# A change to a kernel

A Trainium2 kernel in Tile. Each change is traced through the code before it is run; then its result is given, and at the end why.

## The inputs

From the reference program:

~~~python
D_MODEL = 1024
BATCH = 1
SEQ = 256
DEPTH = 2
BLOCK = 128
NORM_EPS = 1e-6
SWA_WINDOW = 128
SWA_HEADS = 4
SWA_KV_HEADS = 2
SWA_HEAD_DIM = 64
CONV_WIDTH = 256
CONV_K = 3
MLA_HEADS = 4
MLA_Q_RANK = 256
MLA_KV_RANK = 128
MLA_NOPE_DIM = 64
MLA_ROPE_DIM = 32
MLA_V_DIM = 64
ROPE_THETA = 10000.0
SB_HEADS = 4
SB_HEAD_DIM = 64
GROUP_WIDTH = 256
N_GROUPS = 4
D_MIX = GROUP_WIDTH * N_GROUPS
A_Q = SWA_HEADS * SWA_HEAD_DIM
A_KV = SWA_KV_HEADS * SWA_HEAD_DIM
SB_W = SB_HEADS * SB_HEAD_DIM
IN_SIZES = (A_Q, A_KV, A_KV,
            CONV_WIDTH, CONV_WIDTH, CONV_WIDTH,
            MLA_Q_RANK, MLA_KV_RANK, MLA_ROPE_DIM,
            SB_W, SB_W, SB_W,
            D_MIX)
D_IN = int(sum(IN_SIZES))
SPLIT_IDX = [int(v) for v in np.cumsum(IN_SIZES)[:-1]]
N_META = 16
DN_HEADS = 4
DN_DK = 128
DN_DV = 128
DN_KEY = DN_HEADS * DN_DK
DN_VAL = DN_HEADS * DN_DV
CONV_W = 4
CHUNK = 64
SA_HEADS = 8
SA_DH = 64
SA_W = SA_HEADS * SA_DH
IDX_HEADS = 8
IDX_DH = 64
K_MAX = 256
def setup_inputs(seed=0):
    out = dict(first_inputs(seed))
    for name, value in second_inputs(seed + 1).items():
        if name != "x":
            out[name + "_2"] = value
    return out
def setup_inputs(seed=0):
    import zlib
    import numpy as np
    out = dict(_drawn_inputs(seed))
    spreads = {}
    factors = {'attn_sinks': 2.828,
     'conv_b': 4.582,
     'mla_q_norm': 2.947,
     'dn_norm_g_2': 8.0,
     'b_grp_2': 8.0,
     'b_rtr_2': 7.144}
    for name, (base, spread) in spreads.items():
        noise = np.random.default_rng([zlib.crc32(name.encode()), seed]).standard_normal(out[name].shape)
        drawn = base * np.exp(spread * noise) if base else spread * noise
        out[name] = __import__('jax').numpy.asarray(drawn.astype(out[name].dtype))
    for name, factor in factors.items():
        out[name] = (out[name] * factor).astype(out[name].dtype)
    return out
~~~

## The kernel

This version passes the check below. Parts that the changes do not touch are left out, as marked.

~~~python
import numpy as np
import concourse.bass as bass
import concourse.tile as tile
from concourse import mybir
F = mybir.dt.float32
FR = mybir.dt.float32r
BF = mybir.dt.bfloat16
I32 = mybir.dt.int32
AF = mybir.ActivationFunctionType
OP = mybir.AluOpType
AX = mybir.AxisListType
PSUM = bass.MemoryType.PSUM
NEG = -1.0e30
D = 1024
TM1 = 256
CAP = 64
MAIN = 64
EPS = 1e-6
WARM0 = 20
ASIDE = ({0: (0,), 1: (), 2: ()}, {1: (), 2: ()})
EARLY = (0, 0), (0, 1)
RING2 = 13, 14
FIRSTW = 3
EXTRA = 6, 7
LATE = 12
PIECE = 512
WARM3 = (4, 4, 8), (4, 4, 24)
WARM2 = 24, 10, 10
WARM1 = 8
GORD = (1, 3, 2, 0)
SEQ = (1, "conv", 3, 2, 0)
PAIRS = [*range(0, 16), *range(32, 48), *range(16, 32), *range(48, 64)]
SWAP = [(i + 16) % 32 for i in range(32)]
# ... lines 34 to 45 left out
    same = (j // 64) == (i // 64)
# ... lines 47 to 68 left out
_C = _consts()
MASKS = ["lt", "causal_neg", "window_neg", "dn_a", "dn_l", "lev1", "lev2", "lev4", "lev8", "lev16", "lev32", "lev1t", "ident"]
FIRST = ["freq", "eps6", "one", "ident"]
# ... lines 72 to 75 left out
NFIRST = sum(_COFF[_k][1] for _k in FIRST)
CONST = np.concatenate([_C[_k] for _k in _COFF], 1)
CMASK = np.concatenate([_C[_k] for _k in MASKS], 1)
# ... lines 79 to 91 left out
TT = ((0, 16), (16, 144), (144, 272))
ALPHA = float((2.0 * 2) ** 0.25)
def _cols(w, idx):
    return w[:, idx].reshape(8, 128, len(idx)).transpose(1, 0, 2).reshape(128, -1)
# ... lines 96 to 174 left out
class K:
    def __init__(self, tc, ins, outs):
        self.tc, self.nc, self.ins, self.outs = tc, tc.nc, ins, outs
        self.flip = 0
        self.ring = 4
    def c(self, name):
        o, n = _COFF[name]
        return self.cst[:, o:o + n]
    def b(self, name):
        o = MASKS.index(name) * 128
        return self.mask[:, o:o + 128]
    def ps(self, tag="ps"):
        return self.pp.tile([128, 512], F, name=tag, tag=tag, bufs=4)
    def sb(self, pool):
        def make(shape, name, dt=F, tag=None, bufs=1):
            n = int(np.prod(shape[1:])) * (2 if dt == BF else 4) * bufs
            self.rec[tag or name] = max(n, self.rec.get(tag or name, 0))
            return pool.tile(shape, dt, name=name, tag=tag or name, bufs=bufs)
        self.rec = {}
        return make
    def evac(self, out, in_, eng=None):
        nc = self.nc
        if eng is None:
            self.flip ^= 1
            eng = "a" if self.flip else "v"
        if eng == "a":
            nc.scalar.copy(out, in_)
        else:
            nc.vector.tensor_copy(out, in_)
    def setup(self, ctx):
        nc, tc = self.nc, self.tc
        self.cp = ctx.enter_context(tc.tile_pool(name="const", bufs=1))
        self.wp = ctx.enter_context(tc.tile_pool(name="wring", bufs=1))
        self.rp = ctx.enter_context(tc.tile_pool(name="resid", bufs=1))
        x = [self.rp.tile([128, 1024], F, name=f"x{t}", tag=f"h{t + 1}") for t in range(2)]
        self.pp = ctx.enter_context(tc.tile_pool(name="psum", bufs=4, space=PSUM))
        self.cst = self.cp.tile([128, CONST.shape[1]], F, name="cst")
        self.pos_i = self.cp.tile([128, 2], I32, name="pos_i")
        self.vec1 = [self.cp.tile([128, V1N], F, name=f"vec1_{l}") for l in range(2)]
        self.vec2 = [self.cp.tile([128, V2N], F, name=f"vec2_{l}") for l in range(2)]
# ... lines 215 to 220 left out
        self.code, self.gate, self.rk = (self.cp.tile([128, 3, n], F, name=m) for m, n in (("rcode", 2), ("rgate", 2), ("rrk", 32)))
        self.nri = self.cp.tile([128, 1], I32, name="nri")
        self.h0 = self.rp.tile([128, 1024], F, name="h0", tag="h0")
        self.junk = self.cp.tile([128, 512], BF, name="junk")
        self.ident = self.c("ident")
        self.mask = self.cp.tile([128, CMASK.shape[1]], BF, name="mask")
        self.identb, self.causb, self.windb = self.b("ident"), self.b("causal_neg"), self.b("window_neg")
        self.pick = self.cp.tile([128, 15], FR, name="pick")
        onesr = self.cp.tile([128, 1], FR, name="onesr")
        self.oner, self.onesr = onesr, onesr.to_broadcast([128, 128])
        self.onesb = self.cp.tile([128, 128], BF, name="onesb")
        nc.vector.memset(self.onesb, 1.0)
        self.zerob = self.cp.tile([128, 128], BF, name="zerob")
        nc.vector.memset(self.zerob, 0.0)
        self.mhalf = self.cp.tile([128, 8], F, name="mhalf")
        nc.vector.memset(self.mhalf, -0.5)
        return x
    def warm(self, n):
        p = self.ps().rearrange("p (i c) -> p i c", i=4)
        for i in range(n):
            m = self.nc.tensor.matmul(p, self.zerob, self.zerob[:, None, :].to_broadcast([128, 4, 128]), start=True, stop=True)
            self.tc.keep_in_program_order(m)
    def late(self, raw):
        nc = self.nc
        nc.sync.dma_start(self.cst[:, NFIRST:], self.ins["cst"][:, NFIRST:])
        nc.sync.dma_start(self.vec1[1], self.ins["vec1"][1])
        nc.sync.dma_start(self.h0[:16], self.ins["meta"])
        for l in range(2):
            nc.sync.dma_start(self.vec2[l], self.ins["vec2"][l])
        nc.sync.dma_start(raw, self.ins["cmask"])
        nc.vector.tensor_copy(self.mask, raw)
        nc.vector.tensor_copy(self.oner, self.c("one"))
        nc.vector.memset(self.pick.bitcast(F), 0.0)
        nc.vector.memset(self.pick.bitcast(F)[:, 7:8], 1.0)
    def wtile(self, src, cols, k=8):
        w = self.wp.tile([128, 2048], F, name="w", tag="w", bufs=self.ring)
        self.nc.sync.dma_start(w[:, :k * cols], src)
        return w[:, :k * cols].rearrange("p (k c) -> p k c", k=k)
    def wsplit(self, sb, src, cols, k=8, tags=None, aside=0):
        nc = self.nc
        n = k * cols
        w = self.wp.tile([128, 2048], F, name="w", tag="w", bufs=self.ring)
# ... lines 263 to 278 left out
    def act_set(self, name):
        return self.tc.keep_in_program_order(self.nc.scalar.preload_act_table_set(name)).ins
    def rsqrt(self, out, in_, scale, eps, mul=1.0):
        nc = self.nc
        nc.scalar.activation(out, in_, AF.Ln, bias=self.c(eps)[:in_.shape[0]], scale=scale)
        nc.scalar.activation(out, out, AF.Exp, scale=-0.5)
    def rope_tables1(self, tmp):
        nc = self.nc
        self.cs1 = self.cp.tile([128, 2, 2, 16], F, name="cs1")
# ... lines 288 to 310 left out
    def block1(self, x):
        with self.tc.tile_pool(name="act1", bufs=1, reuse_waits="tile") as ap:
# ... lines 313 to 330 left out
    def sums1(self, sb, x, t):
        ss = sb([128, 2], "ss", bufs=2)
        for hf in range(2):
            self.nc.scalar.activation(sb([128, 512], "junkx", BF, tag="bc"), x[t][:, hf * 512:(hf + 1) * 512], AF.Square,
                                      accum_out=ss[:, hf:hf + 1])
        return ss
    def rs1(self, sb, ss, n=128, eps=EPS):
        nc = self.nc
        b = sb([128, 1], "rsb", bufs=3)[:n]
        nc.vector.tensor_scalar(b, ss[:n, 0:1], 1.0 / D, eps, op0=OP.mult, op1=OP.add)
        rs = sb([128, 1], "rs", bufs=3)[:n]
        nc.scalar.activation(rs, ss[:n, 1:2], AF.Ln, bias=b, scale=1.0 / D)
        self.rooted = nc.scalar.activation(rs, rs, AF.Exp, scale=-0.5)
        return rs
    def scale1(self, sb, x, t, first=False):
# ... lines 346 to 373 left out
    def layer1(self, l, x, sb):
# ... lines 375 to 378 left out
        V = lambda k, i=0: vec[:, V1OFF[k] + i:V1OFF[k] + i + 1]
# ... lines 380 to 386 left out
        def unit(u):
            i = units.index(u)
            for j, n in enumerate(units[:min(i + (2 if i < 14 else 4), len(units))]):
                if n in ready:
                    continue
                place = places.get(j, "AB"[j % 2])
                tags = {"sp": ("sp", "lz"), "h": ("hh", "hl")}.get(place, ("whi" + place, "wlo" + place))
                if n == "av":
                    ready[n] = self.wsplit(sb, self.ins["w1av"][l], 160, tags=tags)
                elif str(n)[0] == "o":
                    ready[n] = self.wsplit(sb, self.ins["w1out"][l, int(n[1])], 256, tags=tags)
                else:
                    ready[n] = self.wsplit(sb, self.ins["w1in"][l, n], 256, tags=tags)
            return ready[u]
        def fm(u, half, p=None):
            w = unit(u)
            p = self.ps("mm")[:, :256] if p is None else p
            c = slice(half * 128, half * 128 + 128)
            for j, (a, b) in enumerate(((w[0], hh), (w[0], hl), (w[1], hh))):
                for k in range(8):
                    nc.tensor.matmul(p, a[:, k, c], b[:, k], start=j == 0 and k == 0, stop=j == 2 and k == 7)
            return p
        def tm(u, t, n):
            w = unit(u)
            p = self.ps("mm")[:, :n]
            s = slice(t * 128, (t + 1) * 128)
            for j, (a, b) in enumerate(((hh, w[0]), (hl, w[0]), (hh, w[1]))):
                for k in range(8):
                    nc.tensor.matmul(p, a[:, k, s], b[:, k], start=j == 0 and k == 0, stop=j == 2 and k == 7)
            return p
# ... lines 417 to 460 left out
        def gate(g):
            p = self.ps("mm")
            for i in range(2):
                fm(9 + g, i, p[:, i * 256:(i + 1) * 256])
                if i:
                    self.silu(sg[:, 2 * g:2 * g + 2].rearrange("p i q -> p (i q)"), p, sb([128, 512], "ge"))
                yield
            here.add(("g", g))
# ... lines 469 to 485 left out
        yh, yl = sb([128, 8, 256], "yh", FR), sb([128, 8, 256], "yl", FR)
        def finish(g):
            s2 = k2("s2").rearrange("p (i q) -> p i q", i=2)
            nc.scalar.activation(s2, y[:, 2 * g:2 * g + 2], AF.Square)
            p = self.ps()
            for i in range(2):
                nc.tensor.matmul(p[:, :256], self.c("ones"), s2[:, i], start=i == 0, stop=i == 1)
            rg = sb([128, 256], "rg")
            self.rsqrt(rg, p[:, :256], 1.0 / 256, "eps6")
            for i in range(2):
                yy = y[:, 2 * g + i]
                nc.vector.scalar_tensor_tensor(yy, yy, V("ggrp", 2 * g + i), rg, op0=OP.mult, op1=OP.mult)
                nc.gpsimd.tensor_mul(yy, yy, sg[:, 2 * g + i])
            s = slice(2 * g, 2 * g + 2)
            nc.scalar.copy(yh[:, s], y[:, s])
            nc.vector.tensor_sub(yl[:, s], y[:, s], yh[:, s].bitcast(F))
        def wait(*names):
            while not all(n in here for n in names):
                yield
# ... lines 505 to 525 left out
        def softmax(t, ps, scale, sinks):
            P = (k4("P1") if t else k2("P0")).rearrange("p (h k) -> p h k", h=4)
# ... lines 528 to 576 left out
        def attend():
# ... lines 578 to 613 left out
            for i in range(2):
                H = slice(i, 4, 2)
# ... lines 616 to 652 left out
            for hp in range(2):
                H = slice(2 * hp, 2 * hp + 2)
# ... lines 655 to 682 left out
            def c_terms(h):
                r = slice(64 * (h % 2), 64 * (h % 2) + 64)
                return [(qn[r, h // 2], kn[r, h // 2]), (qr[r, h // 2], kr[r])]
# ... lines 686 to 705 left out
            def a_terms(h):
                r = slice(64 * (h // 2), 64 * (h // 2) + 64)
                return [(aq[r, h % 2], ak[r])]
# ... lines 709 to 716 left out
        def norms():
            for g in GORD:
                yield from wait(g, ("g", g))
                finish(g)
                yield
# ... lines 722 to 728 left out
        gm = self.wp.tile([128, 2048], F, name="gm", tag="w", bufs=self.ring) if l else None
# ... lines 730 to 734 left out
        def out(t, us, groups):
            for g in groups:
                for u in us:
                    hf = u // 2
                    if (t, hf) not in acc:
                        acc[t, hf] = self.ps("mm")
                    o = acc[t, hf][:, (u % 2) * 256:(u % 2 + 1) * 256]
                    w = unit(f"o{u}")
                    s = slice(t * 128, (t + 1) * 128)
                    for j, (a, b) in enumerate(((yh, w[0]), (yl, w[0]), (yh, w[1]))):
                        for k in (2 * g, 2 * g + 1):
                            nc.tensor.matmul(o, a[:, k, s], b[:, k], start=u % 2 == 0 and (g, j, k) == (GORD[0], 0, 2 * g),
                                             stop=u % 2 == 1 and (g, j, k) == (GORD[-1], 2, 2 * g + 1))
        def sums(t, hf, ss):
            p = acc[t, hf]
            nc.scalar.activation(self.junk, p, AF.Square, accum_out=ss[:, hf:hf + 1])
            nc.vector.tensor_mul(mx[t][:, hf * 512:(hf + 1) * 512], p, gpost[:, hf * 512:(hf + 1) * 512])
        def add(t, ss):
            rs = self.rs1(small, ss)
            for hf in range(2):
                c = slice(hf * 512, (hf + 1) * 512)
                nc.vector.scalar_tensor_tensor(x[t][:, c], mx[t][:, c], rs, x[t][:, c], op0=OP.mult, op1=OP.add)
# ... lines 757 to 775 left out
        def post():
            sums(1, 0, ssq[1])
            add(1, ssq[1])
        return post
    def silu(self, out, p, e):
        nc = self.nc
        nc.scalar.activation(e, p, AF.Exp, scale=-1.0)
        nc.scalar.activation(e, e, AF.Ln, bias=self.c("one")[:e.shape[0]])
        nc.scalar.activation(e, e, AF.Exp, scale=-1.0)
        nc.vector.tensor_mul(out, e, p)
    def rpow(self, out, in_, scale, eps):
        nc = self.nc
        n = in_.shape[0]
        nc.gpsimd.tensor_scalar(out, in_, scale, eps, op0=OP.mult, op1=OP.add)
        nc.gpsimd.tensor_tensor(out, out, self.mhalf[:n, :in_.shape[1]], op=OP.pow)
    def rows(self, dst, l, name):
        src = self.ins["rows2"]
        off = src.offset + (l * 4 + ROWS2.index(name)) * 1024
        self.nc.scalar.dma_start(dst, bass.AP(tensor=src.tensor, offset=off, ap=[[0, 128], [512, 2], [1, 512]]))
        return [dst[:, 0], dst[:, 1]]
    def turned(self, h, tiles):
        res = {}
        for t in tiles:
            n = TT[t][1] - TT[t][0]
            for q in range(2):
                p = res[t, q] = self.ps()
                for c in range(4):
                    self.nc.tensor.transpose(p[:, c * 128:c * 128 + n], h[t][:n, (4 * q + c) * 128:(4 * q + c + 1) * 128],
                                             self.ident[:n, :n])
        return res
    def transposed(self, dst, h, tiles, lo=None, eng=None, got=None):
        nc = self.nc
        for (t, q), p in (got or self.turned(h, tiles)).items():
            a, b = TT[t]
            v = p.rearrange("p (c n) -> p c n", c=4)[:, :, :b - a]
            o = dst[:, 4 * q:4 * q + 4, a:b]
            if lo is None:
                self.evac(o, v, eng)
            else:
                nc.scalar.copy(o, v)
                nc.vector.tensor_sub(lo[:, 4 * q:4 * q + 4, a:b], v, o.bitcast(F))
    def spreads(self, u, s, n, between=None):
        nc = self.nc
        nm, q = s[:n, 2:3], s[:, 3:5]
        nc.vector.tensor_scalar(nm, s[:n, 0:1], s[:n, 1:2], -1.0 / D, op0=OP.add, op1=OP.mult)
        for hf in range(2):
            nc.scalar.activation(self.junk[:n], u[hf][:n], AF.Square, bias=nm, accum_out=q[:n, hf:hf + 1])
        if between:
            between(nm)
        return nm, self.rs1(self.small, q, n, 1e-5)
# ... lines 826 to 828 left out
        def scale(o, v, n, nm, aside):
            for hf in range(2):
                if hf not in aside:
                    nc.vector.scalar_tensor_tensor(o[hf], v[hf], nm, g[hf][:n], op0=OP.add, op1=OP.mult)
# ... lines 833 to 848 left out
    def block2(self, l, h):
        from contextlib import ExitStack
        last = l == 1
        with ExitStack() as ctx:
            ap = ctx.enter_context(self.tc.tile_pool(name=f"act2_{l}", bufs=1, reuse_waits="tile"))
            h1 = self.attn2(l, h, ap, last)
        with ExitStack() as ctx:
            ap = ctx.enter_context(self.tc.tile_pool(name=f"moe_{l}", bufs=1, reuse_waits="tile"))
            post = self.moe(l, h1, ap, last)
        post()
        return h1
    def attn2(self, l, h, ap, last):
        nc = self.nc
        sb = self.sb(ap)
        for tag, w, bufs in (("d2", 512, 16), ("d2m", 64, 10), ("s272", 275, 12), ("P", 432, 2), ("PT", 384, 2), ("sv", 1536, 1),
                             ("bias1", 136, 1), ("bias2", 136, 1), ("ki", 272, 1), ("misc", 272, 1), ("sml", 48, 1), ("ex", 36, 1),
                             ("m8", 8, 4), ("whi0", 2048, 1), ("wlo0", 2048, 1), ("hh", 2176, 1),
                             ("yh", 1088, 1), ("oh", 1088, 1), ("ol", 1088, 1), ("qi", 1088, 1), ("whi1", 2048, 1),
                             ("wlo1", 2048, 1), ("hl", 2176, 1), ("zo", 2176, 1), ("skq", 2176, 1), ("qkv", 3264, 1)):
            sb([128, w], tag, bufs=bufs)
        vec = self.vec2[l]
        V = lambda k, i=0, n=1: vec[:, V2OFF[k] + i:V2OFF[k] + i + n]
# ... lines 871 to 880 left out
        def unit(name, g):
            i = units.index((name, g))
            for n, k in units[:min(i + 2, len(units))]:
                if (n, k) not in ready:
                    j = units.index((n, k))
                    if n == "misc":
                        src, cols = self.ins["w2misc"][l], 80
                    elif n == "wo":
                        src, cols = self.ins["w2out"][l, k], 256
                    else:
                        src, cols = self.ins["w2in"][l, 2 * secs.index(n) + k], 256
                    tags = ("hh", "hl") if (n, k) == ("wo", 2) else (f"whi{(j - j // 20) % 2}", f"wlo{(j - j // 20) % 2}")
                    ready[n, k] = self.wsplit(sb, src, cols, tags=tags, aside=EARLY[l][j] if j < 2 else 0)
            return ready[name, g]
        def proj(p, name, i, a=0):
            w = unit(name, i // 2)
            c = slice((i % 2) * 128, (i % 2) * 128 + (80 if name == "misc" else 128))
            for j, (m, x) in enumerate(((w[0], hh), (w[0], hl), (w[1], hh))):
                for k in range(8):
                    nc.tensor.matmul(p, m[:, k, c], x[:, k, a:], start=j == 0 and k == 0, stop=j == 2 and k == 7)
        def fm(name, i, a=0):
            p = self.ps("mm")[:, :272 - a]
            proj(p, name, i, a)
            return p
# ... lines 905 to 911 left out
        p = self.ps("mm")
# ... lines 913 to 966 left out
        def squares(i):
            c = (4, 5, 6, 7, 0, 1, 2, 3)[i]
            sq = s272("sqk")
            sh, sl = (sb([128, 272], n, FR, tag="s272", bufs=12) for n in ("sqh", "sql"))
            nc.gpsimd.tensor_mul(sq, qkv[:, c], qkv[:, c])
            nc.scalar.activation(sh, qkv[:, c], AF.Square)
            nc.gpsimd.tensor_sub(sl, sq, sh.bitcast(F))
            ready_sq.append((i, c, sh, sl))
        def summed(n):
            for i, c, sh, sl in ready_sq[:n]:
                for j, x in enumerate((sh, sl)):
                    nc.tensor.matmul(pss[:8, :272], self.pick[:, 7 - c:15 - c], x, start=i + j == 0, stop=i + j == 8)
            del ready_sq[:n]
# ... lines 980 to 1011 left out
        def delta():
# ... lines 1013 to 1038 left out
            def tile_(t):
# ... lines 1040 to 1044 left out
                DA, DL = l4("DA") if need else None, l4("DL")
                qd = None
                for r in (1, 0) if need else (1,):
# ... lines 1048 to 1057 left out
                    X = DL if r else DA
                    nc.vector.tensor_add(X[:n, :, :n], hv(px, n)[:n], bc("dn_l" if r else "dn_a"))
                    if t and not r:
                        E = l4("dE")
# ... lines 1062 to 1070 left out
                AT, LT = DA, DL
# ... lines 1072 to 1076 left out
                X, XT = l4("dX"), l4("dXT")
# ... lines 1078 to 1089 left out
                while s <= top:
# ... lines 1091 to 1093 left out
                    M = l4("dM")
                    nc.vector.tensor_mul(M[:n, :, :n], hv(pm, n)[:n], bc(f"lev{s}"))
                    yield
                    if s < top:
# ... lines 1098 to 1102 left out
                        X = X2
# ... lines 1104 to 1108 left out
                    XT = XT2
# ... lines 1110 to 1142 left out
            S = None
            for t, (a, b) in enumerate(TT):
# ... lines 1145 to 1147 left out
                for hd in range(4):
                    nc.tensor.matmul(pv[:n, hd * 128:(hd + 1) * 128], XT[:n, hd, :n], vb[:n, hd], start=hd == 0, stop=t == 0 and hd == 3)
                vn = L4("vn")
                for c in range(2 if t else 1):
# ... lines 1152 to 1156 left out
                    if t:
                        for hd in range(4):
                            nc.tensor.matmul(po[:, hd * 128 + 64 * c:hd * 128 + 64 * c + 64], S[:, hd], qd[:, hd, r],
                                             start=c == 0 and hd == 0, stop=False)
                    yield
                    if not (t == 2 and c == 1):
# ... lines 1163 to 1172 left out
                        S = S2
                        yield
                if t or not last:
                    for hd in range(4):
                        nc.tensor.matmul(po[:, hd * 128:hd * 128 + n], vn[:n, hd], AT[:n, hd, :n], start=t == 0 and hd == 0, stop=hd == 3)
                    self.evac(oT[:, :, a:b], hv(po, n))
                yield
            for hd in range(4):
# ... lines 1181 to 1190 left out
                yield
        yh = big("yh", "yh", FR)
        oh, ol = big("oh", "oh", FR), big("ol", "ol", FR)
        def select():
            rcos, rsin = self.c("rcos"), self.c("rsin")
            def rope(dst, name, i, a=0):
                raw, t = (s272(n)[:, a:] for n in ("raw", "rt"))
                self.evac(raw, fm(name, i, a), "a")
                nc.vector.stream_shuffle(t, raw, SWAP)
                nc.vector.tensor_mul(t, t, rsin[:, a:])
                nc.gpsimd.tensor_mul(raw, raw, rcos[:, a:])
                nc.vector.tensor_add(dst[:, a:], raw, t)
# ... lines 1203 to 1215 left out
            for hd in range(8):
                for t in (1, 2):
                    a, b = TT[t]
                    r = slice(64 * (hd % 2), 64 * (hd % 2) + 64)
                    p = self.ps("mm")
                    nc.tensor.matmul(p[:, :b], qi[r, hd // 2, a:b], ki[r, :b], start=True, stop=True)
                    rl = s272("irl")
# ... lines 1223 to 1229 left out
            for t in (1, 2):
                a, b = TT[t]
                nc.vector.tensor_add(sc[t][:, a:b], sc[t][:, a:b], self.causb)
            skq = sb([128, 8, 272], "skq")
            sk, sq_ = skq[:, :4], skq[:, 4:]
            bias = {}
            for j in range(8):
# ... lines 1237 to 1240 left out
                for t in (1, 2):
                    a, b = TT[t]
                    m8 = sb([128, 8], "m8", bufs=4)
                    nc.vector.max(m8, sc[t][:, :b])
                    nc.vector.match_replace(out=sc[t][:, :b], in_to_replace=m8, in_values=sc[t][:, :b], imm_value=-3.0e38)
                yield
            for t in (1, 2):
                a, b = TT[t]
                bs = sb([128, 272], f"bias{t}", BF)
                nc.vector.tensor_scalar(bs[:, :b], sc[t][:, :b], -2.0e38, NEG, op0=OP.is_gt, op1=OP.mult)
# ... lines 1251 to 1261 left out
            sv = [svt[:, t] for t in range(3)]
            for t, (a, b) in enumerate(TT):
                p = self.ps("mm")
                n = b - a if t else 32
                for i in range(4):
# ... lines 1267 to 1270 left out
            yield
            tiles = (1, 2) if last else (0, 1, 2)
            OFF = {0: 416, 1: 0, 2: 144}
            Pm = {}
            def probs(hd):
                hp, r = hd // 2, slice(64 * (hd % 2), 64 * (hd % 2) + 64)
                P = sb([128, 432], "P", bufs=2)
# ... lines 1278 to 1280 left out
                for t in tiles:
                    a, b = TT[t]
                    n = b - a
                    p = self.ps("mm")
                    mask = bias[t] if t else self.causb
                    nc.tensor.matmul(p[:n, :b], self.identb[:n, :n], mask[:n, :b], start=True, stop=False)
# ... lines 1287 to 1296 left out
                return P
            yl = big("yl", "qi", FR)
            P = probs(0)
            for hd in range(8):
# ... lines 1301 to 1304 left out
                if hd % 2 == 0:
                    po = self.ps()
                pt = self.ps("mm")
                for t in (1, 2):
                    nc.tensor.transpose(pt[:, (t - 1) * 128:t * 128], P[:, OFF[t] + 16:OFF[t] + 144], self.ident)
                nc.tensor.transpose(pt[:, 256:384], P[:, OFF[2] + 144:OFF[2] + 272], self.ident)
                if hd % 2:
                    pm = self.ps("mm")
                    for t in tiles:
                        a, b = TT[t]
                        nc.tensor.transpose(pm[:32, a:b], Pm[hp][:b - a, t].rearrange("p h c -> p (h c)"), self.ident[:b - a, :b - a])
                    PM = s272("PM", 32)
                    self.evac(PM[:, q0:], pm[:32, q0:272])
                PT = sb([128, 384], "PT", bufs=2)
# ... lines 1319 to 1322 left out
                if hd % 2:
                    c = slice(128 * hp, 128 * hp + 128)
                    nc.tensor.matmul(po[:, 16:272], sv[0][:32, c], PM[:, 16:], start=False, stop=last)
                    if not last:
                        nc.tensor.matmul(po[:, :16], sv[0][:32, c], PM[:, :16], start=False, stop=True)
                if hd % 2:
                    nc.scalar.copy(yh[:, hp, q0:], po[:, q0:272])
                    nc.vector.tensor_sub(yl[:, hp, q0:], po[:, q0:272], yh[:, hp, q0:].bitcast(F))
                P = nxt
            self.yl = yl
        acc = {}
        def out(hf, t, parts):
            a, b = TT[t]
            n = b - a
            p = acc[hf, t]
            for part in parts:
                hi, lo = (yh, self.yl) if part else (oh, ol)
                for g in range(2):
                    w = unit("wo", 2 * hf + g)
                    for j, (x, ww) in enumerate(((hi, 0), (lo, 0), (hi, 1))):
                        for k in range(4):
                            nc.tensor.matmul(p[:n, g * 256:(g + 1) * 256], x[:, k, a:b], w[ww][:, 4 * part + k],
                                             start=part == 0 and g == 0 and j == 0 and k == 0,
                                             stop=part == 1 and g == 1 and j == 2 and k == 3)
                        yield
        def early():
            for t in (1, 2):
                acc[0, t] = self.ps()
                yield from out(0, t, (0,))
        self.values = False
        self.rnd = 0
        run = [delta(), select()]
        first = run[0]
        with self.tc.issue_after(exps):
            while run:
                rnd = getattr(self, "rnd", 0)
                self.rnd = rnd + 1
                for g in list(run):
                    for _ in range(2 if g is first and rnd % 2 == 0 else 1):
                        try:
                            next(g)
                        except StopIteration:
                            run.remove(g)
                            break
                if first not in run and self.values and not acc:
                    run.append(early())
        yl = self.yl
        gb = sb([128, 4, 512], "gb", tag="skq")
        g1, b1 = self.rows(gb[:, 0:2], l, "ln1_g_2"), self.rows(gb[:, 2:4], l, "ln1_b_2")
        ut = sb([128, 6, 512], "lnu", tag="qkv")
        u = {t: [ut[:, 2 * t], ut[:, 2 * t + 1]] for t in range(3)}
        hT = sb([128, 8, 272], "hT", tag="zo")
        us = {t: sb([128, 6], "lnu_s", bufs=3) for t in range(3)}
        halves = [slice(0, 512), slice(512, 1024)]
        spread, pl = {}, {}
        def product(hf, t, parts):
            n = TT[t][1] - TT[t][0]
            if (hf, t) not in acc:
                acc[hf, t] = self.ps("mm")
            yield from out(hf, t, parts)
            nc.vector.scalar_tensor_tensor(u[t][hf][:n], h[t][:n, halves[hf]], ALPHA, acc[hf, t][:n], op0=OP.mult, op1=OP.add,
                                           accum_out=us[t][:n, hf:hf + 1])
        def turn(t, hf):
            a, b = TT[t]
            n = b - a
            p = self.ps()
            for c in range(4):
                nc.tensor.transpose(p[:, c * 128:c * 128 + n], u[t][hf][:n, c * 128:(c + 1) * 128], self.ident[:n, :n])
            nc.scalar.copy(hT[:, 4 * hf:4 * hf + 4, a:b], p.rearrange("p (c n) -> p c n", c=4)[:, :, :n])
        def logit(t, hf):
            a, b = TT[t]
            if hf == 0:
                pl[t] = self.ps()
            for k in range(4 * hf, 4 * hf + 4):
                nc.tensor.matmul(pl[t][:b - a, :36], hT[:, k, a:b], gw[:, k], start=k == 0, stop=k == 7)
        def norm(t):
            n = TT[t][1] - TT[t][0]
            spread[t] = self.spreads([x[:n] for x in u[t]], us[t], n, lambda nm: [
                nc.vector.scalar_tensor_tensor(h[t][:n, c], u[t][hf][:n], nm, g1[hf][:n], op0=OP.add, op1=OP.mult)
                for hf, c in enumerate(halves)])
        def finish(t):
            n = TT[t][1] - TT[t][0]
            for hf, c in enumerate(halves):
                nc.vector.scalar_tensor_tensor(h[t][:n, c], h[t][:n, c], spread[t][1], b1[hf][:n], op0=OP.mult, op1=OP.add)
        def logits(t):
            n = TT[t][1] - TT[t][0]
            nm, rs = spread[t]
            lg = self.lg[:n, t]
            nc.vector.scalar_tensor_tensor(lg, gB[:n, 0], nm, pl[t][:n, :36], op0=OP.mult, op1=OP.add)
            nc.vector.scalar_tensor_tensor(lg, lg, rs, gB[:n, 1], op0=OP.mult, op1=OP.add)
        def steps(gen, **at):
            for i, _ in enumerate(gen):
                at.get(f"s{i}", lambda: None)()
        steps(product(0, 1, (1,)))
        steps(product(0, 2, (1,)))
        steps(product(1, 1, (0, 1)), s0=lambda: turn(1, 0), s1=lambda: turn(2, 0))
        norm(1)
        steps(product(1, 2, (0, 1)), s0=lambda: turn(1, 1), s1=lambda: (logit(1, 0), logit(1, 1)), s2=lambda: logit(2, 0))
        logits(1)
        finish(1)
        norm(2)
        zero = () if last else product(0, 0, (0, 1))
        self.warm(WARM3[l][0])
        steps(zero, s0=lambda: turn(2, 1), s1=lambda: logit(2, 1))
        if last:
            turn(2, 1)
            self.warm(WARM3[l][1])
            logit(2, 1)
        logits(2)
        self.route(sb, (1, 2), 0 if last else 16)
        finish(2)
        if not last:
            steps(product(1, 0, (0, 1)))
            norm(0)
            turn(0, 0), turn(0, 1), logit(0, 0), logit(0, 1)
            logits(0)
            finish(0)
            self.route(sb, (0,), 16)
        self.act_set("silu_and_others")
        self.warm(WARM3[l][2])
        return h
    def route(self, sb, tiles, room):
        nc = self.nc
        T = len(tiles)
        ts = slice(tiles[0], tiles[-1] + 1)
        lg, code, gate, rk = (x[:, ts] for x in (self.lg, self.code, self.gate, self.rk))
        iota = lambda n: self.c("i32")[:, None, :n].to_broadcast([128, T, n])
        S = lambda nm, n=None, dt=F: sb([128, T] + ([n] if n else []), nm, dt)
        wide = lambda x, n: x[:, :, None].to_broadcast([128, T, n])
        def first_max(x, n, m, at, hot):
            nc.vector.tensor_reduce(m, x, axis=AX.X, op=OP.max)
            c = S(f"rcand{n}", n)
            nc.vector.tensor_tensor(c, x, m[:, :, None].to_broadcast([128, T, n]), op=OP.is_equal)
            nc.vector.scalar_tensor_tensor(c, c, -64.0, iota(n), op0=OP.mult, op1=OP.add)
            nc.vector.tensor_reduce(at, c, axis=AX.X, op=OP.min)
            nc.vector.tensor_tensor(hot, c, at[:, :, None].to_broadcast([128, T, n]), op=OP.is_equal)
# ... lines 1459 to 1466 left out
        mk, at = S("rmk", 2), S("rat", 2)
# ... lines 1468 to 1472 left out
        for k in range(2):
            nc.vector.tensor_mul(oh[:, k].rearrange("p t (g e) -> p t g e", g=4), og[:, :, :, None].to_broadcast([128, T, 4, 8]),
                                 hot[k][:, :, None, :].to_broadcast([128, T, 4, 8]))
        sel = S("rsel", 32, BF)
        nc.vector.tensor_add(sel, oh[:, 0], oh[:, 1])
        nc.vector.tensor_sub(eg, lg[:, :, :4], wide(gm, 4))
        nc.scalar.activation(eg, eg, AF.Exp)
# ... lines 1480 to 1483 left out
        if tiles[0]:
            p = self.ps()
            P4 = p[:, :96].rearrange("p (t c) -> p t c", c=32)
            lt, ones = self.b("lt"), self.onesb
            nc.tensor.matmul(P4[:, :2], lt, sel, start=True, stop=False)
            nc.tensor.matmul(P4[:, 2], ones, sel[:, 1], start=False, stop=False)
            nc.tensor.matmul(P4[:, 1:3], ones, sel[:, 0:1].to_broadcast([128, 2, 32]), start=False, stop=True)
        den = S("rden")
        nc.vector.tensor_add(den, md[:, :, 0], md[:, :, 1])
        nc.vector.tensor_mul(den, den, sg)
        nc.vector.reciprocal(den, den)
        nc.vector.tensor_reduce(gm, eg, axis=AX.X, op=OP.max)
        nc.vector.tensor_mul(den, den, gm)
        nc.vector.tensor_mul(gate, md, wide(den, 2))
        nc.vector.scalar_tensor_tensor(code, wide(ga, 2), 8.0, at, op0=OP.mult, op1=OP.add)
        nc.vector.tensor_scalar(code, code, 512.0, 64.0 * 9 * 512 - 1, op0=OP.mult, op1=OP.add)
        if tiles[0]:
            nc.vector.scalar_tensor_tensor(rk, P4[:, :2], room + 1.0, sel, op0=OP.add, op1=OP.mult)
            self.count(sb, P4[:, 2], MAIN - room)
        else:
            nc.vector.scalar_tensor_tensor(rk[:, 0], sel[:, 0], self.c("col"), sel[:, 0], op0=OP.mult, op1=OP.add)
        wk = sb([128, 2, T, 32], "rwork")
        nc.vector.tensor_mul(wk, oh, rk[:, None].to_broadcast([128, 2, T, 32]))
        ck = sb([128, 2, T], "rck")
        nc.vector.tensor_reduce(ck, wk, axis=AX.X, op=OP.add)
        nc.vector.tensor_add(code, code, ck.rearrange("p k t -> p t k"))
    def moe(self, l, h, ap, last):
        nc = self.nc
        sb = self.sb(ap)
        tiles = (1, 2) if last else (0, 1, 2)
        T = len(tiles)
        q0 = 16 if last else 0
        nr = RING2[l]
        for i in range(nr):
            sb([128, 2048], f"w2r{i}")
        units = []
        for i in range(16):
            a = [(self.ins["w13"][l, 2 * i + s, :, q * 2048:(q + 1) * 2048], 4) for s in range(2) for q in range(2)]
            b = [(self.ins["w2e"][l, 2 * i + s], 2) for s in range(2)]
            units += [a] if i % 2 == 0 else [a, ahead, b] if i % 2 else []
            ahead = b
        units = [x for u in units for x in u]
        got = {}
        slot = {EXTRA[0]: "yh", EXTRA[1]: "yl"}
        rest = [u for u in range(len(units)) if u not in slot]
        for i, u in enumerate(rest):
            i -= FIRSTW
            slot[u] = f"w2r{i % (nr + self.ring)}" if i >= 0 and i % (nr + self.ring) < nr else None
        queue = rest[:LATE] + list(EXTRA) + rest[LATE:]
        seq = [0]
        def wunits(n):
            res = []
            for u in range(seq[0], seq[0] + n):
                while u not in got:
                    v = queue.pop(0)
                    src, k = units[v]
                    if slot[v]:
                        w = sb([128, 2048], slot[v])
                    else:
                        w = self.wp.tile([128, 2048], F, name="w", tag="w", bufs=self.ring)
                    self.tc.keep_in_program_order(nc.sync.dma_start(w, src))
                    got[v] = w.rearrange("p (k c) -> p k c", k=k)
                res.append(got[u])
            seq[0] += n
            return res
        for n in ("yh", "yl"):
            sb([128, 2048], n)
        code, gate = self.code[:, 3 - T:], self.gate[:, 3 - T:]
        rkm = {t: self.rk[:, t] for t in (1, 2)}
        part = {}
        for t in (1, 2):
            hi, lo = sb([128, 1024], f"hi{t}", FR), sb([128, 1024], f"lo{t}", FR)
            nc.scalar.copy(hi, h[t])
            nc.gpsimd.tensor_sub(lo, h[t], hi.bitcast(F))
            part[t] = (hi, lo)
        nm = 0 if last else 16
        xg = sb([128, 8, 4, CAP], "xg")
        def ohs():
            if last:
                both = self.rp.tile([128, 2, 4, CAP], FR, name="OH", tag="h0")
                return {t: both[:, t - 1] for t in (1, 2)}
            return {t: sb([128, 4, CAP], f"OH{t}", FR) for t in (1, 2)}
        def onehot(g):
            OH = ohs()
            for t in (1, 2):
                nc.vector.tensor_tensor(OH[t], self.c("i64")[:, None, :].to_broadcast([128, 4, CAP]),
                                        rkm[t][:, 4 * g:4 * g + 4, None].to_broadcast([128, 4, CAP]), op=OP.is_equal)
            return OH
        OHn = onehot(0)
        if nm:
            p = self.ps()
            for k in range(8):
                nc.tensor.transpose(p[:, k * 16:(k + 1) * 16], h[0][:16, k * 128:(k + 1) * 128], self.ident[:16, :16])
            nc.vector.tensor_copy(xg[:, :, :, :nm], p[:, :128].rearrange("p (k c) -> p k c", k=8)[:, :, None, :].to_broadcast([128, 8, 4, 16]))
            mend = sb([128, 16], "mend")
            nc.gpsimd.tensor_add(mend, self.ident[:, :16], self.ident[:, 64:80])
            macc = sb([128, 2, 512], "macc")
        R = sb([128, 4, 272], "rowsR")
        def spread():
            for r in range(4):
                p = self.ps()
                for j, t in enumerate(tiles):
                    a, b = TT[t]
                    n = b - a
                    src = (code if r < 2 else gate)[:n, j, r % 2:r % 2 + 1]
                    nc.tensor.matmul(p[:, a:b], src.to_broadcast([n, 128]), self.ident[:n, :n], start=j == 0, stop=j == T - 1)
                self.evac(R[:, r, q0:], p[:, q0:272])
# ... lines 1591 to 1596 left out
        def flush(final=False):
            for t in (1, 2):
                a, b = TT[t]
                n = b - a
                for hf in range(2):
                    p = self.ps()
                    for j, (ot, ys) in enumerate(pend):
                        for m in range(2):
                            nc.tensor.matmul(p, ot[:, a:a + 128], ys[hf][m], start=j == 0 and m == 0,
                                             stop=j == len(pend) - 1 and m == 1)
                    c = slice(hf * 512, (hf + 1) * 512)
                    if fresh[0]:
# ... lines 1609 to 1612 left out
                if final:
                    spread2[t] = self.spreads(halves(acc[t]), sums[t], n)
            if final and nm:
                for hf in range(2):
                    p = self.ps()
# ... lines 1618 to 1626 left out
        for g in range(8):
            OH = OHn
            passes = [(x, OH[t]) for t in (1, 2) for x in part[t]]
            for k in range(0, 8, 2):
                p = self.ps()
                for kk in range(2):
                    for i, (x, o) in enumerate(passes):
                        nc.tensor.matmul(p[:, kk * 256:(kk + 1) * 256], x[:, (k + kk) * 128:(k + kk + 1) * 128],
                                         o.rearrange("p e c -> p (e c)"), start=i == 0, stop=i == len(passes) - 1)
                self.evac(xg[:, k:k + 2, :, nm:].rearrange("p k e c -> p (k e) c"), p.rearrange("p (i c) -> p i c", c=CAP)[:, :, nm:])
            def first(pr, hook=None, at=4):
                i = 2 * g + pr
                w = wunits(4)
                w13 = w[:2], w[2:]
                ph = self.ps("mm")
                for k in range(8):
                    if k == at and hook:
                        hook()
                    for s in range(2):
                        nc.tensor.matmul(ph[64 * s:64 * s + 64], xg[:, k, 2 * pr + s],
                                         w13[s][k // 4][:, k % 4], start=k == 0, stop=k == 7)
                ident = self.c("slot")[:, i:i + 1]
# ... lines 1649 to 1660 left out
                return ot, hid
            def turn(hid):
                p = self.ps()
                for f in range(2):
                    nc.tensor.transpose(p[:, f * 128:(f + 1) * 128], hid[:, f * 128:(f + 1) * 128], self.ident)
                hidT = sb([128, 2, 128], "hidT", bufs=2)
                self.evac(hidT.rearrange("p f c -> p (f c)"), p[:, :256], "a")
                return hidT
            def second(pr, ot, hidT, hook=None):
                w2 = wunits(2)
                ys = []
                if pr == 0:
                    ytiles[g] = sb([128, 4, 512], "yh", FR), sb([128, 4, 512], "yl", FR)
                for hf in range(2):
                    if hf and hook:
                        hook()
                    p = self.ps("mm")
                    for f in range(2):
                        for s in range(2):
                            nc.tensor.matmul(p[64 * s:64 * s + 64], hidT[:, f, 64 * s:64 * s + 64],
                                             w2[s][:, f, hf * 512:(hf + 1) * 512], start=f == 0, stop=f == 1)
                    yh, yl = (y[:, 2 * pr + hf] for y in ytiles[g])
                    nc.scalar.copy(yh, p)
                    nc.vector.tensor_sub(yl, p, yh.bitcast(F))
                    ys.append((yh, yl))
                    sums0.append(p)
                pend.append((ot, ys))
            def meta():
                for hf, p in enumerate(sums0):
                    if started:
                        nc.vector.tensor_add(macc[:, hf], macc[:, hf], p)
                    else:
                        nc.vector.tensor_copy(macc[:, hf], p)
                sums0.clear()
                started.append(1)
            turned = []
            o0, h0 = first(0, spread if g == 0 else None, 7)
            o1, h1 = first(1, lambda: turned.append(turn(h0)))
            second(0, o0, turned[0], lambda: turned.append(turn(h1)))
            if nm:
                meta()
# ... lines 1702 to 1706 left out
            if g == 7:
                gb = self.wp.tile([128, 2, 1024], F, name="gb", tag="w", bufs=self.ring)
# ... lines 1709 to 1712 left out
            if g == 7:
                if nm:
                    meta()
                self.overflow(l, sb, rkm, R, part, acc, sums, ohs)
                nc.scalar.copy(sb([128, 1], "oid"), pend[-1][1][1][0][:, :1].bitcast(F))
                self.act_set("natural_log_exp_and_others")
            flush(g == 7)
            if nm and g < 7:
                meta()
            sums0.clear()
        def post():
            self.layernorm([(acc[t], halves(acc[t]), sums[t], TT[t][1] - TT[t][0], spread2[t], ASIDE[l][t]) for t in (1, 2, 0)[:T]],
                           halves(gb[:, 0]), halves(gb[:, 1]))
        return post
    def count(self, sb, lengths, room):
        nc = self.nc
        mxc = sb([128, 1], "mxc")
        nc.vector.tensor_reduce(mxc, lengths, axis=AX.X, op=OP.max)
        self.rounds = (272 - MAIN + CAP - 1) // CAP
        cmp = sb([128, 5], "cmp")
        for r in range(self.rounds):
            nc.vector.tensor_scalar(cmp[:, r:r + 1], mxc, float(room + CAP * r), None, op0=OP.is_gt)
        nr = sb([128, 1], "nr")
        nc.vector.tensor_reduce(nr, cmp[:, :self.rounds], axis=AX.X, op=OP.add)
        nc.vector.tensor_copy(self.nri, nr)
    def overflow(self, l, sb, rkm, R, part, acc, sums, ohs):
# ... lines 1739 to 1744 left out
        with tc.For_i(0, nrv, 1):
            nc.vector.tensor_scalar(base, base, float(CAP), None, op0=OP.add)
            nc.vector.memset(ef, -1.0)
            with tc.For_i(0, 32, 1) as e:
                w13 = []
                for q in range(2):
                    w = self.wp.tile([128, 2048], F, name="w", tag="w", bufs=self.ring)
# ... lines 1752 to 1755 left out
                nc.vector.tensor_scalar(oe, self.c("i32"), ef, None, op0=OP.is_equal)
                xg = sb([128, 8, CAP], "oxg", tag="w2r1")
                OH = {t: o[:, 0] for t, o in ohs().items()}
                for t in (1, 2):
# ... lines 1760 to 1763 left out
                    nc.vector.tensor_scalar(OH[t], self.c("s64"), re, None, op0=OP.is_equal)
                passes = [(x, OH[t]) for t in (1, 2) for x in part[t]]
                for k in range(8):
                    p = self.ps()
                    for i, (x, o) in enumerate(passes):
                        nc.tensor.matmul(p[:, :CAP], x[:, k * 128:(k + 1) * 128], o, start=i == 0, stop=i == len(passes) - 1)
                    self.evac(xg[:, k], p[:, :CAP])
                ident = sb([128, 1], "oid")
                nc.vector.scalar_tensor_tensor(ident, ef, 512.0, base, op0=OP.mult, op1=OP.add)
# ... lines 1773 to 1783 left out
                ph = self.ps("mm")
# ... lines 1785 to 1787 left out
                w = self.wp.tile([128, 2048], F, name="w", tag="w", bufs=self.ring)
# ... lines 1789 to 1799 left out
                    p = self.ps("mm")
# ... lines 1801 to 1827 left out
def kernel(**inputs):
    import concourse.bacc as bacc
    from concourse.bass_utils import run_bass_kernel_spmd
    arrays = {**host1(inputs), **host2(inputs)}
    nc = bacc.Bacc("TRN2", target_bir_lowering=False, num_devices=1, dynamic_dma_scratch_size=1024)
    ins = {n: nc.dram_tensor(n, a.shape, mybir.dt.from_np(a.dtype), kind="ExternalInput").ap() for n, a in arrays.items()}
    out = nc.dram_tensor("out", (2, 128, D), F, kind="ExternalOutput").ap()
    with tile.TileContext(nc) as tc:
        program(tc, ins, out)
    r = run_bass_kernel_spmd(nc, [arrays], core_ids=[0])
    return r.results[0]["out"].reshape(1, 256, D)
~~~

## The check

Each version is built for the chip and then run in the instruction-level simulator with its race detector on. The run must end, and the outputs must be finite and agree with the reference within bounds. A version can fail by a data race, a semaphore race, a deadlock, NaN or inf, wrong values, a read of memory that it has not written, or a refusal by the build. The simulator fills memory that was never written with NaN and refuses most reads of bytes that still belong to an earlier tile. Tile gives a tile its slot at its first write; tiles of one tag take their slots in the order in which the code first writes them, while other ready work may be reordered; a deadlock over slots is found when the kernel is built.

## Change 1, to the kernel above

~~~diff
--- before.py
+++ after.py
@@ -1341,9 +1341,9 @@
                     w = unit("wo", 2 * hf + g)
                     for j, (x, ww) in enumerate(((hi, 0), (lo, 0), (hi, 1))):
                         for k in range(4):
-                            nc.tensor.matmul(p[:n, g * 256:(g + 1) * 256], x[:, k, a:b], w[ww][:, 4 * part + k],
-                                             start=part == 0 and g == 0 and j == 0 and k == 0,
-                                             stop=part == 1 and g == 1 and j == 2 and k == 3)
+                            self.mm = nc.tensor.matmul(p[:n, g * 256:(g + 1) * 256], x[:, k, a:b], w[ww][:, 4 * part + k],
+                                                       start=part == 0 and g == 0 and j == 0 and k == 0,
+                                                       stop=part == 1 and g == 1 and j == 2 and k == 3)
                         yield
         def early():
             for t in (1, 2):
@@ -1375,11 +1375,14 @@
         us = {t: sb([128, 6], "lnu_s", bufs=3) for t in range(3)}
         halves = [slice(0, 512), slice(512, 1024)]
         spread, pl = {}, {}
-        def product(hf, t, parts):
-            n = TT[t][1] - TT[t][0]
+        def product(hf, t, parts, whole=True):
             if (hf, t) not in acc:
                 acc[hf, t] = self.ps("mm")
             yield from out(hf, t, parts)
+            if whole:
+                residual(hf, t)
+        def residual(hf, t):
+            n = TT[t][1] - TT[t][0]
             nc.vector.scalar_tensor_tensor(u[t][hf][:n], h[t][:n, halves[hf]], ALPHA, acc[hf, t][:n], op0=OP.mult, op1=OP.add,
                                            accum_out=us[t][:n, hf:hf + 1])
         def turn(t, hf):
@@ -1415,29 +1418,33 @@
                 at.get(f"s{i}", lambda: None)()
         steps(product(0, 1, (1,)))
         steps(product(0, 2, (1,)))
+        if not last:
+            steps(product(0, 0, (0, 1)))
         steps(product(1, 1, (0, 1)), s0=lambda: turn(1, 0), s1=lambda: turn(2, 0))
         norm(1)
         steps(product(1, 2, (0, 1)), s0=lambda: turn(1, 1), s1=lambda: (logit(1, 0), logit(1, 1)), s2=lambda: logit(2, 0))
         logits(1)
         finish(1)
         norm(2)
-        zero = () if last else product(0, 0, (0, 1))
-        self.warm(WARM3[l][0])
-        steps(zero, s0=lambda: turn(2, 1), s1=lambda: logit(2, 1))
         if last:
+            self.warm(WARM3[l][0])
             turn(2, 1)
             self.warm(WARM3[l][1])
             logit(2, 1)
+        else:
+            with self.tc.issue_after(self.mm.ins):
+                steps(product(1, 0, (0, 1), False), s0=lambda: turn(2, 1), s1=lambda: logit(2, 1))
         logits(2)
         self.route(sb, (1, 2), 0 if last else 16)
         finish(2)
         if not last:
-            steps(product(1, 0, (0, 1)))
-            norm(0)
-            turn(0, 0), turn(0, 1), logit(0, 0), logit(0, 1)
-            logits(0)
-            finish(0)
-            self.route(sb, (0,), 16)
+            with self.tc.issue_after(self.ranked.ins):
+                residual(1, 0)
+                norm(0)
+                turn(0, 0), turn(0, 1), logit(0, 0), logit(0, 1)
+                logits(0)
+                finish(0)
+                self.route(sb, (0,), 16)
         self.act_set("silu_and_others")
         self.warm(WARM3[l][2])
         return h
@@ -1498,7 +1505,7 @@
         nc.vector.scalar_tensor_tensor(code, wide(ga, 2), 8.0, at, op0=OP.mult, op1=OP.add)
         nc.vector.tensor_scalar(code, code, 512.0, 64.0 * 9 * 512 - 1, op0=OP.mult, op1=OP.add)
         if tiles[0]:
-            nc.vector.scalar_tensor_tensor(rk, P4[:, :2], room + 1.0, sel, op0=OP.add, op1=OP.mult)
+            self.ranked = nc.vector.scalar_tensor_tensor(rk, P4[:, :2], room + 1.0, sel, op0=OP.add, op1=OP.mult)
             self.count(sb, P4[:, 2], MAIN - room)
         else:
             nc.vector.scalar_tensor_tensor(rk[:, 0], sel[:, 0], self.c("col"), sel[:, 0], op0=OP.mult, op1=OP.add)
@@ -1514,7 +1521,12 @@
         T = len(tiles)
         q0 = 16 if last else 0
         nr = RING2[l]
+        for n, w in (() if last else (("OH1", 256), ("OH2", 256))) + (("xg", 2048), ("hi1", 1024), ("lo1", 1024), ("hi2", 1024), ("lo2", 1024)):
+            sb([128, w], n)
         for i in range(nr):
+            if i == 9:
+                for n in ("yh", "yl"):
+                    sb([128, 2048], n)
             sb([128, 2048], f"w2r{i}")
         units = []
         for i in range(16):
@@ -1546,8 +1558,6 @@
                 res.append(got[u])
             seq[0] += n
             return res
-        for n in ("yh", "yl"):
-            sb([128, 2048], n)
         code, gate = self.code[:, 3 - T:], self.gate[:, 3 - T:]
         rkm = {t: self.rk[:, t] for t in (1, 2)}
         part = {}
~~~

### Trace

1. Hunks in order.
- `out`: the matmul's result is also kept in `self.mm`; operands and flags are unchanged.
- `product`: gains `whole=True`; its closing vector instruction moves into `residual(hf, t)`, touching `u[t][hf]`, `h[t]`, `us[t]` and an `acc` bank.
- Sequence: for layer 0, `product(0, 0, (0, 1))` moves ahead of `product(1, 1, ...)`. `product(1, 0, (0, 1), False)` moves ahead of `logits(2)`, inside `issue_after(self.mm.ins)`. The first warm call stays only for the last layer. `residual(1, 0)` and the tile 0 tail go inside `issue_after(self.ranked.ins)`.
- `route`: the vector instruction writing `rk` is kept in `self.ranked`.
- `moe`: tags OH1, OH2 (layer 0), xg, hi1, lo1, hi2, lo2 are declared before the ring; yh and yl are declared at `i == 9`.

2. New names. Is `self.mm` set before `self.mm.ins`? `steps(product(0, 1, (1,)))` drives `out`, which assigns it at every matmul. On entering the block, the latest assignment is the last matmul of `product(1, 2, (0, 1))`. The argument is evaluated once on entry, so later assignments inside the block do not move the anchor. `self.ranked` is set under `if tiles[0]:`; `route(sb, (1, 2), ...)` has `tiles[0]` = 1 and runs before the block that uses it. Instruction results carrying `.ins` appear already in `act_set`. Both names are defined in time.

3. `product` by hand. For (0,1) with parts (1,): `out` yields three times for each of g = 0, 1, then `residual(0, 1)` runs. For (1,0) with parts (0,1): twelve yields, i = 0..11. s0 fires `turn(2, 1)` after the first four matmuls, s1 fires `logit(2, 1)` after the next four. With `whole` False, nothing reads the bank until the later call. `residual` looks up `acc[hf, t]`, filled under (1, 0). The arithmetic is the same instruction with n = 16 for tile 0.

4. Weights. Does `product(0, 0)` find wo 0 and wo 1? `early` has already called `unit("wo", 0)` and `unit("wo", 1)`, whose lookahead `units[:min(i + 2, len(units))]` brings up to wo 2, in hh/hl. wo 3 is written only when `unit("wo", 2)` is first asked, in `product(1, 1)`. The moved product therefore reads wo 0 and wo 1 before any code writes wo 3 into a whi/wlo slot: earlier users, then the new tile. `product(1, 0)` uses wo 2 and wo 3, the last tiles of their tags. The tags' release order is simpler than before, when tile 0's reads of wo 0 stood after wo 3's load in the code.

5. PSUM slots. The "mm" tag has 4. `early` puts (0,1) and (0,2) in "ps". The "mm" order is acc[0,0], acc[1,1], acc[1,2], acc[1,0]: four tiles. Could acc[1,0], held longer, starve something? Between its first write and `residual(1, 0)`, the printed lines of `route`, `turn`, `logit` and `warm` take only `self.ps()`, tag "ps". The next "mm" users are in `moe`, after it in the code. For "ps": (0,1), (0,2), turn(1,0), turn(2,0), turn(1,1), pl[1], pl[2], turn(2,1), P4, turn(0,0), turn(0,1), pl[0]. At turn(2,1) only pl[1] and pl[2] can be long-lived; `logits(1)` and `logits(2)` need nothing from tiles after that of turn(2,1). pl[2] frees only after turn(2,1), and the tag's 4 slots leave room for both.

6. Accumulation flags. In acc[1,0] the first matmul is part 0, g 0, j 0, k 0 with start, which clears the bits over the bank on the written quadrant; the g = 1 columns then find clear bits and overwrite, as the Trainium skill's page "PSUM — Partial Sum Buffer" describes for groups on disjoint columns of one bank. `turn(2, 1)` and `logit(2, 1)`, interleaved, use banks of another tag. No other start reaches this bank.

7. Edges and cycles. Block one: PE instructions follow the last matmul of product(1,2). Is any of them an ancestor of that matmul? `turn(2, 1)` reads `u[2][1]`, written by `residual(1, 2)`, which follows it; `logit(2, 1)` follows the turn; product(1,0) reads weights and yh, yl, oh, ol, all made before. No cycle. Block two: vector instructions follow `ranked`, whose inputs are P4 and `sel` of tiles 1 and 2. Does P4 or `sel` need a block instruction? The shared `route` tags (`rsel`, `rden`, bufs 1) are first written by the (1, 2) call, and the (0,) call waits for those. `finish(2)` touches `spread[2]` and h[2] and stands outside. Edges point backwards in the code; no printed slot order opposes them.

8. Data of tile 0. `residual(0, 0)` now writes `u[0][0]` and `us[0]` column 0 early; h[0] is unmodified until `norm(0)`, whose between-hook writes it after both residuals in code. `us` has 3 buffers, so none of its three tiles waits for another's slot. `norm(0)` reads columns 0 and 1, both written by then. The `self.small` tags rs and rsb have 3 buffers; `spread[1]` and `spread[2]` are read by `finish(1)` and `finish(2)` before the third norm in code, so each slot has an earlier end. Legality: `residual` is a vector instruction with one PSUM tensor, within the one-PSUM-input limit.

9. Last layer. `steps(())` is gone, which did nothing; the two warms, `turn(2, 1)` and `logit(2, 1)` keep their order. `product(0, 0)` and `product(1, 0)` are under `not last`. For layer 0 the removed warm only wrote a scratch "ps" bank nobody read, so no consumer loses a producer.

10. `moe` tags. Sizes: OH 4*64 = 256, xg 8*4*64 = 2048, hi/lo 1024, yh/yl 2048 floats. Later tiles: `[128, 4, CAP]`, `[128, 8, 4, CAP]`, `[128, 1024]`, `[128, 4, 512]`, all 4-byte, equal to the declarations. The tags existed already, so the total does not grow; for the last layer OH lives in `self.rp` and is left out. `nr` is 13 or 14, so `i == 9` occurs once: yh and yl are declared in both layers before `wunits` uses them as EXTRA.

11. Address reuse. The new order moves every ring slot over different attention tiles. Can a prefetch wait for something that waits for it? The prefetches are kept in order among themselves, and the wo loads precede them in code. No attention instruction reads moe data, while `rows` loads go through `nc.scalar.dma_start`. A moved slot may wait longer for lnu or hT, but those readers finish independently. The declared placeholders are never written, the pattern that `w2r` already had.

12. Weighing. Nothing found fails. The riskiest access is `residual(1, 0)` reading acc[1,0] long after its matmuls; it is closed by the four "mm" tiles and the "ps"-only code between. What remains is unseen scheduling around `issue_after` and the new moe layout. The forecast is a pass.

Verdict before the run: it passes the check (chance of passing: 88 in 100).

### Result

The version passed the check.

## Why change 1 passed

A near version deadlocked:

~~~text
DeadlockException: Deadlock detected!
Tile whi1_5969 (needed by I-5971, InstTensorCopy from kernel.py::271) is waiting for a slot of tag 'whi1' (without tag= or offset=, a tile's tag is its name) of pool 'act2_0' (bufs=1); all of that tag's slots are held by whi1_5428.
If the tiles on a line above must be live at the same time, raise bufs= for their tag or give some of them another tag.
  line 1845, in kernel: with tile.TileContext(nc) as tc:
~~~

From that version to this one:

~~~diff
--- before.py
+++ after.py
@@ -1419,4 +1419,6 @@
         steps(product(0, 1, (1,)))
         steps(product(0, 2, (1,)))
+        if not last:
+            steps(product(0, 0, (0, 1)))
         steps(product(1, 1, (0, 1)), s0=lambda: turn(1, 0), s1=lambda: turn(2, 0))
         norm(1)
@@ -1432,6 +1434,5 @@
         else:
             with self.tc.issue_after(self.mm.ins):
-                steps(product(0, 0, (0, 1), False), s0=lambda: turn(2, 1), s1=lambda: logit(2, 1))
-                steps(product(1, 0, (0, 1), False))
+                steps(product(1, 0, (0, 1), False), s0=lambda: turn(2, 1), s1=lambda: logit(2, 1))
         logits(2)
         self.route(sb, (1, 2), 0 if last else 16)
@@ -1439,5 +1440,4 @@
         if not last:
             with self.tc.issue_after(self.ranked.ins):
-                residual(0, 0)
                 residual(1, 0)
                 norm(0)
~~~

The delicate place is the ring of out-projection weights. `out` for half 0 reads `unit("wo", 0)` and `unit("wo", 1)`. `product(1, 1)` asks for `unit("wo", 2)`, whose lookahead also loads wo 3, and wo 3 goes into a `whi`/`wlo` pair with bufs=1. That slot frees only after every reader of its earlier tile.

In the near version `product(0, 0)` stood inside `issue_after(self.mm.ins)`. There `self.mm` is the last matmul of `product(1, 2, (0, 1))`, which reads wo 3. So the last readers of wo 0 and wo 1 waited for a matmul that needed wo 3, and wo 3 waited for one of their slots. The message shows the slot wait, not the edge: `whi1_5969` waits for tag `whi1`, held by `whi1_5428`. These are likely wo 3 and wo 0 or wo 1; the `units` list that would name them is left out.

In this version `steps(product(0, 0, (0, 1)))` stands before `product(1, 1, ...)`, outside the block. Of the products only `product(1, 0)` follows the anchor, and it reads wo 2 and wo 3, which no later wo load replaces; `turn(2, 1)` and `logit(2, 1)`, also in the block, read no wo tile. In the passing kernel `product(0, 0)` also stood after wo 3's load in the code, but no added edge held it behind a matmul that reads wo 3.

The rule that a slot waits for its readers is Tile's, and the message confirms it.

On a chip. No chip run of this version is shown, and a pass in the simulator leaves that open.

The trace in hindsight. The forecast was right. Steps 4 and 7 decided it: step 4 places `product(0, 0)` before wo 3 is first written and calls wo 2 and wo 3 "the last tiles of their tags"; step 7 finds no ancestor of the anchor in the first block. Together they close the real risk, though step 12 names another access, the late read of acc[1,0], as the riskiest and never says that a slot wait plus the new edge could form the cycle. Which `whi`/`wlo` index wo 3 takes rests on the left-out `units` list. Step 11 partly rested on unseen scheduling; the result settles that the build found no slot deadlock and that the simulator raised no fault.

To carry over. When instructions are put behind an anchor with `issue_after`, check whether any of them is the last reader of a bufs=1 slot that the anchor's own operands need.
